# A change to a kernel

A Trainium2 kernel in raw Bass. Each change is traced through the code before it is run; then its result is given, and at the end why.

## The inputs

From the reference program:

~~~python
D_MODEL = 1024
BATCH = 1
SEQ = 256
DEPTH = 1
EPS = 1e-5
HYENA_WIDTH = D_MODEL // 2
SHORT_CONV = 3
FILTER_EMB_DIM = 17
FILTER_BANDS = (FILTER_EMB_DIM - 1) // 2
FILTER_HIDDEN = 64
DECAY_TARGET = 1e-2
FAST_DECAY_PCT = 0.3
SLOW_DECAY_PCT = 1.5
ATTN_HEADS = 4
ATTN_HEAD_DIM = 64
ATTN_V_DIM = 2 * ATTN_HEAD_DIM
ATTN_WIDTH = ATTN_HEADS * ATTN_V_DIM
Q_BLOCK = 128
N_BRANCHES = 2
IN_COLS = 3 * HYENA_WIDTH + 3 * ATTN_WIDTH + N_BRANCHES * D_MODEL
N_EXPERTS = 32
TOP_K = 4
D_EXPERT = D_MODEL
SWIGLU_LIMIT = 7.0
SWIGLU_ALPHA = 1.702
EXPERT_BLOCK = 256
kernel_name = "hybrid_hyena_diffattn_moe_adaln"
~~~

The reference program's inputs, by name, type and shape:

~~~text
x: float32 [1, 256, 1024]
c: float32 [1, 1024]
w_ada: float32 [1, 1024, 6144]
b_ada: float32 [1, 6144]
norm_mix_g: float32 [1, 1024]
w_in: float32 [1, 1024, 5120]
b_in: float32 [1, 5120]
hy_conv_w: float32 [1, 3, 1536]
hy_conv_b: float32 [1, 1536]
filt_w1: float32 [1, 17, 64]
filt_b1: float32 [1, 64]
filt_w2: float32 [1, 64, 64]
filt_b2: float32 [1, 64]
filt_w3: float32 [1, 64, 64]
filt_b3: float32 [1, 64]
filt_w4: float32 [1, 64, 1024]
filt_freq: float32 [1, 64]
hy_d_skip: float32 [1, 512]
lambda_qk: float32 [1, 4, 64]
attn_subln_g: float32 [1, 128]
w_hy_out: float32 [1, 512, 1024]
w_attn_out: float32 [1, 512, 1024]
w_mix_out: float32 [1, 1024, 1024]
norm_ffn_g: float32 [1, 1024]
w_router: float32 [1, 1024, 32]
b_router: float32 [1, 32]
w_gate_up: float32 [1, 32, 1024, 2048]
b_gate_up: float32 [1, 32, 2048]
w_down: float32 [1, 32, 1024, 1024]
b_down: float32 [1, 32, 1024]
final_norm_g: float32 [1024]
~~~

## The kernel

This version passes the check below. Parts that the changes do not touch are left out, as marked.

~~~python
import math
from contextlib import ExitStack
import concourse.bass as bass
from concourse import mybir
F32 = mybir.dt.float32
I32 = mybir.dt.int32
U32 = mybir.dt.uint32
ALU = mybir.AluOpType
ACT = mybir.ActivationFunctionType
AX = mybir.AxisListType
P = 128
D = 1024
L = 256
TT = L // P
KD = D // P
HW = 512
CT = HW // P
HEADS = 4
E = 32
# ... lines 20 to 22 left out
ITEMS = 48
EXTRA = ITEMS - E
EPS = 1e-5
LAM_INIT = 0.2
SLOPES = [2.0 ** (-8.0 * (h + 1) / HEADS) for h in range(HEADS)]
# ... lines 28 to 38 stand in the diff
    f = np.arange(L)
    ang = 2.0 * np.pi * np.outer(t, f) / (2 * L)
    dft = np.concatenate([np.cos(ang), np.sin(ang)], axis=1)
    dft[:, L] = np.cos(np.pi * t)
    wt = np.full(2 * L, 2.0)
    wt[0] = wt[L] = 1.0
    inv = (dft * wt[None, :] / (2 * L)).T
    tl = np.linspace(0.0, 1.0, L, dtype=np.float32)[:, None]
    w = (np.float32(2.0 * math.pi) * np.arange(L, dtype=np.float32)[:, None] / np.float32(L)).astype(np.float32)
    fr = np.linspace(1e-4, 7, 8, dtype=np.float32)[None, :]
# ... lines 49 to 56 stand in the diff
    put("ident", np.eye(P))
    put("tri", (r[:, None] < r[None, :]).astype(np.float32))
    put("iota", r[None, :])
    put("ones", 1.0)
    put("lane", r[:, None])
    put("lane32", r[:, None] % E)
    put("odd", 1 + 2 * np.arange(8)[None, :])
    put("quad", (r[:, None] % E == np.arange(E)[None, :]).astype(np.float32))
    put("item", np.arange(ITEMS)[None, :])
# ... lines 66 to 73 stand in the diff
        top = [0]
        def region(name, words):
            regions[name] = (top[0], words)
            top[0] += words
        for name, words in (
                ("ring", 24576), ("dft", 1024), ("inv", 1024), ("qm", 2048), ("ur", 12 * 258), ("uc", 3072),
                ("kf", 2560), ("x", 2048), ("adr", 1536), ("on", 512), ("xn", 2048), ("ht", 2048),
                ("kt", 1024), ("ve", 1024), ("sc", 1024), ("at", 512), ("ab", 512),
                ("g1b", 1024), ("g2b", 1024), ("gub", 1024),
                ("tab", TABW), ("prm", 128), ("prmT", 128), ("lam", 256), ("bv", 512), ("br", 32),
                ("cs", 256), ("mask", 128), ("actT2", 512), ("modc", 48), ("tiny", 1040)):
# ... lines 85 to 87 left out
        ps = ctx.enter_context(nc.psum_tensor("ps", [P, 8, 512], F32))
        def at(name, off=0, words=None):
            o, w = regions[name]
            words = w - off if words is None else words
            assert off + words <= w, name
            return arena[:, o + off:o + off + words]
        def tab(name):
            o, w = TAB[name]
            return at("tab", o, w)
# ... lines 97 to 99 left out
        ident, tri, iota, ones, lane = tab("ident"), tab("tri"), tab("iota"), tab("ones"), tab("lane32")
        dist = tab("dist").rearrange("p (q k) -> p q k", q=TT)
        ring = [at("ring", 4096 * s, 4096) for s in range(6)]
# ... lines 103 to 106 left out
        xn = at("xn").rearrange("p (t d) -> p t d", t=TT)
        gate_hy = at("xn").rearrange("p (c t) -> p c t", c=KD)
        hT = at("ht").rearrange("p (k t) -> p k t", k=KD)
# ... lines 110 to 112 left out
        merged = at("ht").rearrange("p (c t) -> p c t", c=KD)
        ucv = at("uc").rearrange("p (c t) -> p c t", c=12)
        x0T, x1T, vT = ucv[:, 0:4], ucv[:, 4:8], ucv[:, 8:12]
        y_hyT, y_atT = x0T, x1T
        gate_at = [ucv[:, 8 + i, :] if i < 4 else at("ur", 2048 + 256 * (i - 4), 256) for i in range(KD)]
        w4 = at("ur", 0, 1024)
# ... lines 119 to 125 stand in the diff
        dft = at("dft").rearrange("p (t f) -> p t f", t=TT)
        inv = at("inv").rearrange("p (f t) -> p f t", f=4)
        qT = at("qm", 0, 1024).rearrange("p (h t) -> p h t", h=HEADS)
        kT = at("kt").rearrange("p (h t) -> p h t", h=HEADS)
        ve = at("ve").rearrange("p (t e) -> p t e", t=TT)
        sc = [at("sc", 512 * j, 512).rearrange("p (c k) -> p c k", c=2) for j in range(2)]
        flat = [at("sc", 512 * j, 512) for j in range(2)]
        ab = [at("ab", 256 * j, 256) for j in range(2)]
        aT = [at("at", 256 * j, 256).rearrange("p (k q) -> p k q", k=TT) for j in range(2)]
# ... lines 135 to 141 stand in the diff
        modc = at("modc").rearrange("p (g q j) -> p g q j", g=3, q=4)
        gate1B, gate2B = at("g1b"), at("g2b")
        gs2 = lambda k: modc[:, 2, k // 4, k % 4:k % 4 + 1]
        sh2 = lambda k: modc[:, 1, 2 + k // 4, k % 4:k % 4 + 1]
        x1 = at("xn").rearrange("p (t d) -> p t d", t=TT)
# ... lines 147 to 152 left out
        ss, rs, ss4 = tiny(2), tiny(2), tiny(4)
        lamcol, lam2, negm, sums, rinv, rlam = tiny(1), tiny(2), tiny(4), tiny(4), tiny(4), tiny(2)
# ... lines 155 to 161 left out
        which = tiny(8).rearrange("p (k t) -> p k t", k=TOPK)
# ... lines 163 to 170 left out
        ef = tiny(ITEMS)
        ohI = tiny(ITEMS + 2)
# ... lines 173 to 180 left out
        mixed_gate, squares = tab("dist"), at("kf", 2024, 512)
        GT = oh_words
        hTp = at("ht", 0, 1024).rearrange("p (k s) -> p k s", k=KD)
# ... lines 184 to 187 left out
        actT = tab("dist").rearrange("p (j s) -> p j s", j=4)
# ... lines 189 to 191 left out
        mask = at("mask").rearrange("p (i s) -> p i s", i=2)
        fin = at("xn").rearrange("p (t d) -> p t d", t=TT)
        zT = at("sc", 0, 256)
# ... lines 195 to 208 stand in the diff
            u_ps u_sb v_sb vT_rdy vt_ps vt_sb V_ps Y_rdy yT_ps yhy_rdy lam_a lam_e
            s_ps s_sb negm_rdy exp_done a_rdy aT_ps aT_sb o_ps o_sq on_rdy oT_ps oT_sb
            rb_ps rb_sb pj_ps pj_sb gat_rdy mix_ps x1_rdy out0_done x1_sq  x1T_ps bc_sb x1T_dve x1T_act exc_sb
            log_ps top_rdy top_exp m_rdy rank_ps cnt_ps cnt_sb ex_ps g_all gt_ps gt_sb tables sel0_rdy m01_rdy ga0_act ga0_dve
# ... lines 213 to 215 left out
        S = {n: sem(n) for n in names}
        s_front = [sem(f"front_in{j}") for j in range(6)]
# ... lines 218 to 230 left out
        def sig(eng, ins, name, value):
            ins.then_inc(S[name], 1)
            eng.wait_ge(S[name], value)
        w_ada, w_in = a["w_ada"], a["w_in"]
        ada_after = {1: (1, 0), 3: (1, 1), 4: (2, 0), 5: (2, 1)}
        blocks = [("ada", 0, j) for j in range(4)]
        for j in range(6):
            blocks.append(("in", j, 0))
            if j in ada_after:
                g, pair = ada_after[j]
# ... lines 241 to 252 stand in the diff
                return a["w_attn_out"][0].rearrange("(k p) n -> p k n", p=P)
            rows = a["w_mix_out"][0, 512 * i:512 * (i + 1), :]
            return rows.rearrange("(k p) (h n) -> h p k n", p=P, h=2) if i else rows.rearrange("(k p) n -> p k n", p=P)
        def block_view(b):
            kind = b[0]
            if b == ("mix", 1, 0):
                return ring[where[b] % 6].rearrange("p (h k n) -> p h k n", h=2, k=4)
            k = {"ada": 2, "in": 8, "hy": 4, "att": 4, "mix": 4}[kind]
# ... lines 261 to 266 stand in the diff
        NS = len(slots)
        A0, DA, B0, DB, PAIR = 0, NJ, NJ + NC, 2 * NJ + NC, 2 * (NJ + NC)
# ... lines 269 to 271 left out
        uses_before = [sum(n % NS == k for n in range(PAIR * FIXED)) for k in range(NS)]
# ... lines 273 to 282 left out
        fgB = slots[fixed_slot[1]][:, 0:D]
# ... lines 284 to 286 left out
        def _(sp):
            def wait_used(b):
                kind, i, j = b
                if kind == "ada":
                    sp.wait_ge(S["ada_used"], 4 * i + j + 1)
                elif kind == "in":
                    sp.wait_ge(S["u_ps"], 2 * i + 2)
                elif kind == "mix":
# ... lines 295 to 323 stand in the diff
                    .rearrange("o p n -> p (o n)")
                sp.dma_start(dst, src).then_inc(landed, 16)
            def down(place_, expert, c):
                dst, landed, _ = place_
                src = w_dn[expert, c] if isinstance(expert, int) else w_dn[bass.ds(expert, 1), c]\
                    .rearrange("o p n -> p (o n)")
                sp.dma_start(dst, src).then_inc(landed, 16)
# ... lines 331 to 343 left out
            sp.wait_ge(S["pj_sb"], KD)
# ... lines 345 to 348 left out
            dst, landed, _ = place(0, B0 + 3)
            sp.wait_ge(S["mix_ps"], 3)
            sp.dma_start(dst[:, 0:2048], w_gu[1, 3][:, 0:2048]).then_inc(landed, 16)
            wait_used(blocks[-1])
            sp.dma_start(dst[:, 2048:4096], w_gu[1, 3][:, 2048:4096]).then_inc(landed, 16)
# ... lines 354 to 389 left out
            first_again, landed, _ = place(0, DB + 1)
# ... lines 391 to 396 left out
            sp.wait_ge(S["tables"], 2)
            n_pairs = sp.value_load(table_i[0:1, 48:49], min_val=E // 2, max_val=ITEMS // 2)
            with sp.Fori(FIXED, n_pairs) as p:
                looped_pair(p, expert_of(p * 2), expert_of(p * 2 + 1))
            q = sp.value_load(table_i[0:1, 49:50], min_val=E // 2 - 1, max_val=ITEMS // 2 - 1)
            sp.wait_ge(S["consumed"], used(q, NJ))
            sp.dma_start(fgB, a["final_norm_g"][:].partition_broadcast(P)).then_inc(S["fg_in"], 16)
            for n, h in enumerate((1, 0)):
                sp.wait_ge(S["fin_rdy"], n + 1)
                sp.dma_start(out[0, P:2 * P, 512 * h:512 * (h + 1)], fin[:, 1, 512 * h:512 * (h + 1)])\
                    .then_inc(S["out_done"], 16)
            sp.wait_ge(S["out0_done"], 16 * 2)
# ... lines 409 to 415 stand in the diff
            nc.gpsimd.memset(uraw[:, :, 257:258], 0.0).then_inc(S["pad_zero"], 1)
        @block.tensor
        def _(pe):
            mm = pe.matmul
# ... lines 420 to 446 stand in the diff
                for q in range(4):
                    last = mm(ps[32 * q:32 * q + 32, b, :], ones[:, 0:32], w[:, 0, q * 512:(q + 1) * 512],
                              start=(pair == 0), stop=(pair == 1))
                last.then_inc(S["ada_used"], 2)
            def ada_cols(g, b):
# ... lines 452 to 494 stand in the diff
                if n >= 3:
                    m = n - 3
                    if m in (10, 11):
                        pe.wait_ge(S["v_sb"], m - 9)
                    else:
                        pe.wait_ge(S["u_sb"], m + 1 if m < 10 else m - 1)
                b = n % 3
                if blk == 5:
                    for k in range(KD):
                        last = mm(bank(b), hT[:, k, half * P:(half + 1) * P], w[:, k, :],
                                  start=(k == 0), stop=(k == KD - 1))
# ... lines 506 to 519 stand in the diff
                    ada_pair(g, 5 + g, pair)
            pe.wait_ge(S["vT_rdy"], 1)
            for t in range(TT):
                for c in range(CT):
                    last = pe.transpose(bank(3 + t, 128, c * 128), vT[:, c, t * P:(t + 1) * P], ident)
                last.then_inc(S["vt_ps"], 1)
            unit(12)
            pe.wait_ge(S["vt_sb"], 2)
            unit(13)
            pe.wait_ge(S["ada1_sb"], 1)
            pe.wait_ge(S["ada2_sb"], 1)
            for f in range(4):
                for t in range(TT):
                    last = mm(bank(4 + f), dft[:, t, f * P:(f + 1) * P], vtc[:, t, :],
# ... lines 534 to 550 left out
            pe.wait_ge(S["inv_in"], 16)
# ... lines 552 to 570 left out
            def attention_gate(i):
                m = i // 2
                if i % 2 == 0:
                    if m == 1:
                        pe.wait_ge(S["mc_sb"], 3)
# ... lines 576 to 586 left out
            def router_bias():
                pe.wait_ge(S["mc_sb"], 3)
                pe.wait_ge(S["wr_in"], 16)
# ... lines 590 to 596 left out
            ada_cols(1, 1).then_inc(S["mc_ps"], 1)
            pe.wait_ge(S["ada2_sb"], 2)
            ada_cols(2, 2).then_inc(S["mc_ps"], 1)
# ... lines 600 to 638 left out
            mix = [front_in(("mix", i, 0)) for i in range(2)]
# ... lines 640 to 671 left out
            residual_turned(0, range(KD)).then_inc(S["x1T_ps"], 1)
# ... lines 673 to 685 left out
            residual_turned(1, range(4, KD)).then_inc(S["x1T_ps"], 1)
            router(0, range(4, KD)).then_inc(S["log_ps"], 1)
# ... lines 688 to 690 left out
            router(1, range(4, KD)).then_inc(S["log_ps"], 1)
# ... lines 692 to 721 left out
            def expert_sums():
                pe.wait_ge(S["cnt_sb"], 2)
                mm(bank(1, 48, 384), cntT2[0:E, :], tri[0:E, 0:48], start=True, stop=True).then_inc(S["ex_ps"], 1)
# ... lines 725 to 879 left out
            pe.wait_ge(S["tables"], 2)
            n_pairs = pe.value_load(table_i[0:1, 48:49], min_val=E // 2, max_val=ITEMS // 2)
# ... lines 882 to 888 left out
                scattered(t, h, True).then_inc(S["sc_part"], 1)
        @block.scalar
# ... lines 891 to 926 stand in the diff
            act.dma_start(at("br"), a["b_router"][0].partition_broadcast(P)).then_inc(S["br_in"], 16)
            act.dma_start(inv, a["t_inv"].rearrange("(f p) t -> p f t", p=P)).then_inc(S["inv_in"], 16)
# ... lines 929 to 944 stand in the diff
                    src = ps[:, n % 3, c * 256:(c + 1) * 256]
                    i = 2 * n + c
                    if n < 6:
                        last = A(uraw[:, i, 1:257], src, ACT.Identity, bias=col(C_BHY + i))
                    elif n < 8:
                        h = i - 12
                        last = A(qT[:, h, :], src, ACT.Identity, bias=col(C_BQ + h))
                    elif n < 10:
                        last = A(kT[:, i - 16, :], src, ACT.Identity, bias=col(C_BK + i - 16))
                    else:
                        last = A(gate_hy[:, i - 24, :], src, ACT.Sigmoid, bias=col(C_BG + i - 24))
                last.then_inc(S["u_sb"], 1)
            act.wait_ge(S["pad_zero"], 2)
            for n in range(10):
                evacuate(n)
            for t in range(TT):
                act.wait_ge(S["vt_ps"], t + 1)
                A(vtc[:, t, :], ps[:, 3 + t, :], ACT.Copy).then_inc(S["vt_sb"], 1)
# ... lines 963 to 971 left out
            for j in range(2 * HEADS):
                act.wait_ge(S["negm_rdy"], j + 1)
                for c in range(2):
                    last = A(sc[j % 2][:, c, :], sc[j % 2][:, c, :], ACT.Exp, scale=0.125,
                             bias=negm[:, 2 * (j % 2) + c:2 * (j % 2) + c + 1],
# ... lines 977 to 981 left out
                if j % 2:
# ... lines 983 to 986 left out
                    for c in range(2):
                        last = A(gate_at[2 * m + c], ps[:, m % 3, c * 256:(c + 1) * 256], ACT.Identity,
                                 bias=col(C_BG + 8 + 2 * m + c))
                    last.then_inc(S["u_sb"], 1)
                if j in (4, 7):
# ... lines 992 to 995 left out
                    A(at("bv"), ps[:, 6 + t, :], ACT.Square).then_inc(S["o_sq"], 1)
            for n, g in enumerate((at("uc", 2048, 1024), at("ur", 2048, 1024))):
                act.wait_ge(S["u_sb"], 16 + 2 * n)
                A(g, g, ACT.Sigmoid).then_inc(S["gat_rdy"], 1)
# ... lines 1000 to 1010 left out
            def columns_in(t, half):
                act.wait_ge(S["x1T_ps"], 1 + t + half * t)
                A(hT[:, 4 * half:4 * half + 4, t * P:(t + 1) * P],
                  ps[:, 5, :].rearrange("p (k t) -> p k t", k=4), ACT.Copy).then_inc(S["x1T_act"], 1)
# ... lines 1015 to 1027 left out
            A(gexp, gexp, ACT.Exp).then_inc(S["top_exp"], 1)
            def sigmoid(i):
                act.wait_ge(S["g_rdy"], i + 1)
                A(s_sb, g_sb, ACT.Sigmoid, scale=1.702).then_inc(S["sig_rdy"], 1)
            def act_copy(i, dst=actT):
                act.wait_ge(S["tr_done"], i + 1)
                A(dst.rearrange("p j s -> p (j s)"), ps[:, 7, :], ACT.Copy).then_inc(S["actT_rdy"], 1)
            def gathered_half(p, half):
                act.wait_ge(S["ga_done"], p * 2 + (half + 3))
                for kk in range(4):
                    k = 4 * half + kk
                    last = A(hTp[:, k, :], ps[:, 7 - half, kk * P:(kk + 1) * P], ACT.Identity,
                             scale=gs2(k), bias=sh2(k))
# ... lines 1041 to 1044 left out
            def pair_of(p):
# ... lines 1046 to 1048 left out
                if isinstance(p, int) and p == 0:
                    act.wait_ge(S["gt_ps"], 1)
                    A(GT[64:64 + E, :], ps[0:E, 6, 0:256], ACT.Copy).then_inc(S["gt_sb"], 1)
# ... lines 1052 to 1062 left out
            act.wait_ge(S["tables"], 2)
# ... lines 1064 to 1079 left out
        def _(v):
# ... lines 1081 to 1093 left out
            def rstd_start(dst, src, n):
                w = dst.shape[1]
                m = nwt[:, 0:w]
                step(V.tensor_scalar(m, src, 1.0 / n, EPS, ALU.mult, ALU.add))
                step(V.tensor_scalar(dst.bitcast(I32), m.bitcast(I32), -0.5, float(0x5F3759DF), ALU.mult, ALU.add))
            def rstd_round(dst, done=None):
                w = dst.shape[1]
                m, t = nwt[:, 0:w], nwt[:, 4:4 + w]
                step(V.scalar_tensor_tensor(t, dst, -0.5, dst, ALU.mult, ALU.mult))
                step(V.tensor_tensor(t, t, m, ALU.mult))
                last = V.scalar_tensor_tensor(dst, t, 1.5, dst, ALU.add, ALU.mult)
# ... lines 1105 to 1107 left out
                    last.then_inc(done, 1)
            def rstd(dst, src, n, done=None):
                rstd_start(dst, src, n)
# ... lines 1111 to 1118 stand in the diff
                step(V.tensor_scalar(turns[0:64, :], ang[0:64, :], 1.0 / TWO_PI, magic, ALU.mult, ALU.add))
                step(V.tensor_scalar(turns[0:64, :], turns[0:64, :], -magic, None, ALU.add))
                for part in (6.28125, 0.0019350051879882812, 3.019915981956753e-07):
# ... lines 1122 to 1130 stand in the diff
            cb = at("on", 0, 8)
            step(V.tensor_tensor(cb, at("cs", 0, 8), prmT[:, C_C:C_C + 8], ALU.mult))
            sig(v, V.tensor_copy(cs, cb.unsqueeze(2).to_broadcast([P, KD, 32])), "silu_c", 1)
# ... lines 1134 to 1193 stand in the diff
                        if j % 2 == 0 and kk == 0:
                            total = w[:, 0, :]
                            ins = V.tensor_scalar(total, total, c, None, ALU.mult)
                        else:
                            ins = V.scalar_tensor_tensor(total, w[:, kk, :], c, total, ALU.mult, ALU.add)
                        if j % 2 and kk:
# ... lines 1200 to 1202 left out
            for i in range(12):
# ... lines 1204 to 1206 left out
                wcol = lambda j: col(C_W + 12 * j + i)
# ... lines 1208 to 1215 left out
            v.wait_ge(S["bv_in"], 16)
# ... lines 1217 to 1269 left out
            def head_turned(t):
                v.wait_ge(S["oT_ps"], t + 1)
                V.tensor_scalar(y_atT[:, :, t * P:(t + 1) * P], ps[:, 3, :].rearrange("p (h q) -> p h q", h=HEADS),
                                col(C_SG), 1.0 - LAM_INIT, ALU.mult, ALU.mult).then_inc(S["oT_sb"], 1)
# ... lines 1274 to 1284 left out
            for j in range(1, 2 * HEADS):
# ... lines 1286 to 1291 left out
                if j == 1:
                    gs_cols = at("modc", 32, KD).unsqueeze(2).to_broadcast([P, KD, E])
                    v.wait_ge(S["rb_ps"], 1)
                    v.wait_ge(S["br_in"], 16)
# ... lines 1296 to 1318 left out
            def rows_of(p):
                src = ohI[:, bass.ds(p * 2, 2)] if not isinstance(p, int) else ohI[:, 2 * p:2 * p + 2]
                V.tensor_copy(mask, src.unsqueeze(2).to_broadcast([P, 2, SLOTS])).then_inc(S["mask_rdy"], 1)
# ... lines 1322 to 1379 left out
            def blocks_beyond(dst, cnt, tmp, signal=None):
                step(V.tensor_scalar(dst, cnt, 64.0, None, ALU.is_gt))
                for n, edge in enumerate((128.0, 192.0)):
                    step(V.tensor_scalar(tmp, cnt, edge, None, ALU.is_gt))
                    ins = V.tensor_tensor(dst, dst, tmp, ALU.add)
# ... lines 1385 to 1391 left out
                step(V.tensor_tensor(tmpe, exc[:, 0:E], tab("item")[:, 0:E], ALU.subtract))
# ... lines 1393 to 1396 left out
                step(V.tensor_tensor(wrk, wrk, wide(tab("item")[:, 0:E]), ALU.add))
# ... lines 1398 to 1408 left out
            def select(st):
                for k in range(TOPK):
                    for t in range(TT):
# ... lines 1412 to 1414 left out
                        else:
                            ins = V.scalar_tensor_tensor(Sel[:, t, :], iota, s, Sel[:, t, :], ALU.is_equal, ALU.add)
# ... lines 1417 to 1423 left out
            def weigh(st):
                for k in range(TOPK):
                    for t in range(TT):
                        dst = Wt if k == 0 else Wtmp
# ... lines 1428 to 1471 left out
                step(V.tensor_scalar(tmpe[:, 0:8], tab("odd"), exc[:, 40:41], None, ALU.is_le))
                step(V.tensor_reduce(pairs_f[:, 0:1], tmpe[:, 0:8], AX.X, ALU.add))
                step(V.tensor_scalar(pairs_f[:, 0:1], pairs_f[:, 0:1], float(E // 2), None, ALU.add))
                sig(v, V.tensor_copy(table_i[0:1, 0:ITEMS], ef[0:1, :]), "tables", 1)
                for n in range(1, 3):
                    step(V.tensor_scalar(pairs_f[:, n:n + 1], pairs_f[:, 0:1], -float(n), None, ALU.add))
                sig(v, V.tensor_copy(table_i[0:1, 48:51], pairs_f[0:1, 0:3]), "tables", 2)
# ... lines 1479 to 1526 left out
            v.wait_ge(S["tables"], 2)
# ... lines 1528 to 1542 left out
            step(V.tensor_tensor(ss, halves[:, :, 0], halves[:, :, 1], ALU.add))
            rstd(rs, ss, D, S["fin_rs"])
            v.wait_ge(S["fin_rs"], 1)
            V.scalar_tensor_tensor(fin[:, 1, 512:1024], ps[:, 3, :], rs[:, 1:2], fgB[:, 512:1024], ALU.mult, ALU.mult)\
                .then_inc(S["fin_rdy"], 1)
            V.tensor_scalar(fin[:, 1, 0:512], fin[:, 1, 0:512], rs[:, 1:2], None, ALU.mult).then_inc(S["fin_rdy"], 1)
def kernel(**inputs):
    import numpy as np
    import concourse.bacc as bacc
# ... lines 1552 to 1563 stand in the diff
    out = nc.dram_tensor("out_0", (1, L, D), F32, kind="ExternalOutput").ap()
    build(nc, aps, out)
    r = run_bass_kernel_spmd(nc, [arrays], core_ids=[0])
    return r.results[0]["out_0"]
~~~

## The check

Each version is built for the chip and then run in the instruction-level simulator with its race detector on. The run must end, and the outputs must be finite and agree with the reference within bounds. A version can fail by a data race, a semaphore race, a deadlock, NaN or inf, wrong values, a read of memory that it has not written, or a refusal by the build. The simulator fills memory that was never written with NaN and refuses most reads of bytes that still belong to an earlier tile.

## Change 1, to the kernel above

~~~diff
--- before.py
+++ after.py
@@ -28,11 +28,17 @@
 TWO_PI = 2.0 * math.pi
 TAB = {}
 _at = 0
-for _name, _w in (("ident", P), ("tri", P), ("iota", P), ("ones", P), ("lane", 1), ("lane32", 1), ("odd", 8), ("quad", E),
-                  ("item", ITEMS), ("dist", TT * L)):
+for _name, _w in (("ident", P), ("ones", P), ("lane", 1), ("lane32", 1), ("odd", 8), ("quad", E), ("item", ITEMS),
+                  ("tri", P), ("iota", P), ("dist", TT * L)):
     TAB[_name] = (_at, _w)
     _at += _w
 TABW = _at
+TAB1 = TAB["tri"][0]
+C_C, C_BHY, C_BQ, C_BK, C_BG, C_W, C_CB, C_DS, C_SG, C_F, C_BA, C_GM, C_ROW = \
+    0, 8, 20, 24, 28, 44, 80, 92, 96, 97, 101, 117, 125
+PACKED = ("c", "hy_conv_w", "hy_conv_b", "hy_d_skip", "attn_subln_g", "norm_mix_g", "filt_b1", "filt_b2", "filt_b3",
+          "filt_freq", "t_z", "filt_w1", "filt_w2", "filt_w3")
+FILT = (("z", L), ("w1", 64), ("w2", 64), ("w3", 64))
 def host_tables():
     import numpy as np
     t = np.arange(L)
@@ -49,8 +55,6 @@
     z = np.concatenate([tl, np.cos(fr * w), -np.sin(fr * w)], axis=1)
     deltas = np.linspace(math.log(1e-2) / 1.5, math.log(1e-2) / 0.3, HW, dtype=np.float32)
     decay = np.exp(-tl * np.abs(deltas))
-    back = decay.copy()
-    back[0] = 0.0
     tab = np.zeros((P, TABW), np.float32)
     put = lambda n, v: tab.__setitem__((slice(None), slice(TAB[n][0], TAB[n][0] + TAB[n][1])), v)
     r = np.arange(P)
@@ -66,8 +70,36 @@
     dist = np.abs(np.arange(L)[:, None] - np.arange(L)[None, :]).reshape(TT, P, L)
     put("dist", dist.transpose(1, 0, 2).reshape(P, TT * L))
     c = lambda a: np.ascontiguousarray(a, np.float32)
-    return {"t_small": tab, "t_dft": c(dft), "t_inv": c(inv), "t_z": c(z.T),
-            "t_decay": c(np.stack([decay, back]))}
+    by_rows = lambda a: a.reshape(TT, P, HW).transpose(1, 0, 2).reshape(P, TT * HW)
+    return {"t_small": c(tab[:, :TAB1]), "t_late": c(tab[:, TAB1:]), "t_dft": c(by_rows(dft)), "t_inv": c(inv), "t_z": c(z.T),
+            "t_decay": c(by_rows(decay))}
+def columns(v):
+    import numpy as np
+    cols = np.zeros((P, P), np.float32)
+    def put(c, rows):
+        rows = rows.reshape(-1, P)
+        cols[:, c:c + len(rows)] = rows.T
+    put(C_C, v["c"])
+    put(C_BHY, v["b_in"][0, 0:2560])
+    put(C_BG, v["b_in"][0, 3072:5120])
+    put(C_W, v["hy_conv_w"])
+    put(C_CB, v["hy_conv_b"])
+    put(C_DS, v["hy_d_skip"])
+    put(C_SG, v["attn_subln_g"])
+    put(C_BA, v["b_ada"][0, 0:2048])
+    put(C_GM, v["norm_mix_g"])
+    for i, name in enumerate(("filt_b1", "filt_b2", "filt_b3", "filt_freq")):
+        cols[0:64, C_F + i] = v[name][0]
+    cols[1:, C_ROW] = 1.0
+    return cols
+def filter_pack(v):
+    import numpy as np
+    pack = np.zeros((64, sum(w for _, w in FILT)), np.float32)
+    pack[0:17, 0:L] = v["t_z"]
+    pack[0:17, L:L + 64] = v["filt_w1"][0]
+    pack[:, L + 64:L + 128] = v["filt_w2"][0]
+    pack[:, L + 128:L + 192] = v["filt_w3"][0]
+    return pack
 def build(nc, a, out):
     with ExitStack() as ctx:
         regions = {}
@@ -119,7 +151,7 @@
         kplus = at("ur", 1024, 1024).rearrange("p (t c) -> p t c", t=TT)
         kback = at("on")
         kminus = at("uc", 2048, 1024).rearrange("p (t c) -> p t c", t=TT)
-        decay = at("uc", 0, 2048).rearrange("p (s t c) -> p s t c", s=2, t=TT)
+        decay = at("uc", 0, 1024).rearrange("p (t c) -> p t c", t=TT)
         kA = at("kf", 0, 1024).rearrange("p (f c) -> p f c", f=2)
         kN = at("kf", 1024, 512)
         kB = at("kf", 1536, 1024).rearrange("p (f c) -> p f c", f=2)
@@ -135,7 +167,7 @@
         on = at("on")
         adr = [at("adr", 512 * g, 512) for g in range(3)]
         gain = at("at")
-        prm, prmT = at("prm"), at("prmT")
+        prmT = at("prmT")
         cs = at("cs").rearrange("p (k r) -> p k r", k=KD)
         wr = at("lam").rearrange("p (k e) -> p k e", k=KD)
         wr_scaled = at("cs").rearrange("p (k e) -> p k e", k=KD)
@@ -195,14 +227,13 @@
         w1, w2, w3 = at("sc", 256, 64), at("sc", 320, 64), at("sc", 384, 64)
         hid = at("qm", 0, 256)
         ang, turns = at("kt", 0, 256), at("kt", 256, 256)
-        C_C, C_BHY, C_BQ, C_BK, C_BG, C_W, C_CB, C_DS, C_SG, C_F = 0, 8, 20, 24, 28, 44, 80, 92, 96, 97
         def col(c, p0=0, p1=P):
             return prmT[p0:p1, c:c + 1]
         def sem(name):
             return ctx.enter_context(nc.semaphore(name))
-        names = """tab_in x_in prm_in filt_in decay_in dft_in inv_in ada_in lam_in bv_in br_in wr_in gain_in
+        names = """tab_in late_in x_in prm_in filt_in w4_in ada_half decay_in dft_in inv_in ada_in lam_in bv_in br_in wr_in gain_in
             gub_in bd_in fg_in out_done bd_sb
-            prm_zero  pad_zero prmT_ps prmT_sb sig_c silu_c
+            pad_zero sig_c silu_c
             f1_ps f2_ps f3_ps f4_ps ang_1 ang_2 ang_3 hid_1 hid_2 hid_3 filt_sb
             weighted x_sq xn_rdy xT_ps ada_used ada0_sb ada1_sb ada2_sb mc_ps
             mc_sb h1_sb h1_act kA_ps kN_ps kB_ps kA_sb kf_done
@@ -241,12 +272,14 @@
                 blocks += [("ada", g, 2 * pair), ("ada", g, 2 * pair + 1)]
         blocks += [("in", j, 0) for j in range(6, 10)] + [("hy", 0, 0), ("att", 0, 0), ("mix", 0, 0), ("mix", 1, 0)]
         where = {b: n for n, b in enumerate(blocks)}
+        def front_count(b):
+            return 16 * (where[b] // 6 + 1 + (b == ("mix", 1, 0)))
         def block_source(b):
             kind, i, j = b
             if kind == "ada":
-                return w_ada[0, 256 * j:256 * (j + 1), 2048 * i:2048 * (i + 1)].rearrange("(k p) n -> p k n", p=P)
+                return w_ada[i, j]
             if kind == "in":
-                return w_in[0, :, 512 * i:512 * (i + 1)].rearrange("(k p) n -> p k n", p=P)
+                return w_in[i]
             if kind == "hy":
                 return a["w_hy_out"][0].rearrange("(k p) n -> p k n", p=P)
             if kind == "att":
@@ -261,6 +294,7 @@
             return ring[where[b] % 6].rearrange("p (k n) -> p k n", k=k)
         w_gu, w_dn = a["w_gate_up"], a["w_down"]
         in8, in9, hy, att, mix0, mix1 = (ring[where[b] % 6] for b in blocks[-6:])
+        front_words = lambda b: ring[where[b] % 6] if b[0] in ("ada", "in") else block_view(b)
         slots = [in8, span("dft", 0, 4096), in9, span("kt", 0, 4096), hy, att, span("ur", 4096, 4096), span("ur", 0, 4096),
                  mix0, mix1, span("x", 0, 4096)]
         HALVED = 9
@@ -295,29 +329,24 @@
                     sp.wait_ge(S["mix_ps"], 1 if i == 0 else 5)
                 else:
                     sp.wait_ge(S["pj_ps"], KD)
-            sp.dma_start(at("tab"), a["t_small"]).then_inc(S["tab_in"], 16)
-            sp.wait_ge(S["prm_zero"], 1)
-            rows = lambda v: v.rearrange("(r n) -> r n", n=P)
-            pieces = [(C_C, 8, rows(a["c"][0])), (C_BHY, 20, rows(a["b_in"][0, 0:2560])),
-                      (C_BG, 16, rows(a["b_in"][0, 3072:5120])),
-                      (C_W, 36, a["hy_conv_w"][0].rearrange("j (r n) -> (j r) n", n=P)), (C_CB, 12, rows(a["hy_conv_b"][0])),
-                      (C_DS, 4, rows(a["hy_d_skip"][0])), (C_SG, 1, a["attn_subln_g"])]
-            for r0, n, src in pieces:
-                sp.dma_start(prm[r0:r0 + n, :], src).then_inc(S["prm_in"], 16)
-            for r, name in ((C_F, "filt_b1"), (C_F + 1, "filt_b2"), (C_F + 2, "filt_b3"), (C_F + 3, "filt_freq")):
-                sp.dma_start(prm[r:r + 1, 0:64], a[name]).then_inc(S["prm_in"], 16)
+            sp.dma_start(prmT, a["t_cols"]).then_inc(S["prm_in"], 16)
+            tables = {0: (at("tab", 0, TAB1), a["t_small"], "tab_in"), 1: (at("uc", 0, 1024), a["t_decay"], "decay_in"),
+                      3: (at("dft"), a["t_dft"], "dft_in"), 4: (at("tab", TAB1, TABW - TAB1), a["t_late"], "late_in")}
             for n, b in enumerate(blocks):
                 if n >= 6:
                     wait_used(blocks[n - 6])
                 if b == ("mix", 1, 0):
                     for h in range(2):
                         sp.dma_start(block_view(b)[:, h, :, :], block_source(b)[h]).then_inc(s_front[n % 6], 16)
+                elif b == ("ada", 0, 3):
+                    for h in range(2):
+                        sp.dma_start(front_words(b)[:, 2048 * h:2048 * (h + 1)], block_source(b)[:, 2048 * h:2048 * (h + 1)])\
+                            .then_inc(s_front[n % 6] if h else S["ada_half"], 16)
                 else:
-                    sp.dma_start(block_view(b), block_source(b)).then_inc(s_front[n % 6], 16)
-                if n == 0:
-                    sp.dma_start(decay, a["t_decay"].rearrange("s (t p) c -> p s t c", p=P)).then_inc(S["decay_in"], 16)
-                elif n == 2:
-                    sp.dma_start(dft, a["t_dft"].rearrange("(t p) f -> p t f", p=P)).then_inc(S["dft_in"], 16)
+                    sp.dma_start(front_words(b), block_source(b)).then_inc(s_front[n % 6], 16)
+                if n in tables:
+                    dst, src, name = tables[n]
+                    sp.dma_start(dst, src).then_inc(S[name], 16)
             def gate_up(place_, expert, j):
                 dst, landed, _ = place_
                 src = w_gu[expert, j] if isinstance(expert, int) else w_gu[bass.ds(expert, 1), j]\
@@ -409,7 +438,6 @@
             sp.wait_ge(S["out_done"], 16 * 2)
         @block.gpsimd
         def _(pool):
-            nc.gpsimd.memset(prm, 0.0).then_inc(S["prm_zero"], 1)
             pool.wait_ge(S["filt_sb"], TT)
             pool.wait_ge(S["kB_ps"], 2)
             nc.gpsimd.memset(uraw[:, :, 0:1], 0.0).then_inc(S["pad_zero"], 1)
@@ -420,27 +448,25 @@
             def bank(b, n=512, o=0):
                 return ps[:, b, o:o + n]
             def front_in(b):
-                n = where[b]
-                pe.wait_ge(s_front[n % 6], 16 * (n // 6 + 1) + 16 * (b == ("mix", 1, 0)))
+                pe.wait_ge(s_front[where[b] % 6], front_count(b))
                 return block_view(b)
-            pe.wait_ge(S["tab_in"], 16)
-            pe.wait_ge(S["prm_in"], 16 * 11)
-            pe.transpose(bank(3, 128), prm, ident).then_inc(S["prmT_ps"], 1)
-            pe.wait_ge(S["filt_in"], 16 * 5)
+            pe.wait_ge(S["filt_in"], 16)
             mm(ps[0:64, 0, 0:256], w1[0:17, :], zT[0:17, :], start=True, stop=True).then_inc(S["f1_ps"], 1)
             pe.wait_ge(S["hid_1"], 1)
             mm(ps[0:64, 1, 0:256], w2[0:64, :], hid[0:64, :], start=True, stop=True).then_inc(S["f2_ps"], 1)
-            pe.wait_ge(S["hid_2"], 1)
-            mm(ps[0:64, 2, 0:256], w3[0:64, :], hid[0:64, :], start=True, stop=True).then_inc(S["f3_ps"], 1)
-            def ada_first(b, js):
-                for j in js:
-                    w = front_in(("ada", 0, j))
-                    for kk in range(2):
-                        k = 2 * j + kk
-                        for q in range(4):
-                            last = mm(ps[32 * q:32 * q + 32, b, :], cs[:, k, :], w[:, kk, q * 512:(q + 1) * 512],
-                                      start=(k == 0), stop=(k == KD - 1))
-                    last.then_inc(S["ada_used"], 1)
+            def ada_first(b, j):
+                w = block_view(("ada", 0, j))
+                n = where[("ada", 0, j)]
+                for kk in range(2):
+                    if j == 3 and kk == 0:
+                        pe.wait_ge(S["ada_half"], 16)
+                    else:
+                        pe.wait_ge(s_front[n % 6], 16)
+                    k = 2 * j + kk
+                    for q in range(4):
+                        last = mm(ps[32 * q:32 * q + 32, b, :], cs[:, k, :], w[:, kk, q * 512:(q + 1) * 512],
+                                  start=(k == 0), stop=(k == KD - 1))
+                last.then_inc(S["ada_used"], 1)
             def ada_pair(g, b, pair):
                 pe.wait_ge(S["weighted"], 2 * (g - 1) + pair + 1)
                 w = block_view(("ada", g, 2 * pair))
@@ -452,43 +478,42 @@
                 for j in range(4):
                     last = pe.transpose(bank(b, 128, j * 128), adr[g][:, j * P:(j + 1) * P], ident)
                 return last
+            turned_in = (1, 2, 4, 5)
             def rows_turned(ks):
                 for k in ks:
                     for t in range(TT):
-                        last = pe.transpose(bank(k // 2, 128, (k % 2) * 256 + t * 128), xn[:, t, k * P:(k + 1) * P],
+                        last = pe.transpose(bank(turned_in[k // 2], 128, (k % 2) * 256 + t * 128), xn[:, t, k * P:(k + 1) * P],
                                             ident)
                 return last
             pe.wait_ge(S["silu_c"], 1)
-            pe.wait_ge(S["prmT_sb"], 1)
-            ada_first(3, (0,))
+            ada_first(3, 0)
+            pe.wait_ge(S["hid_2"], 1)
+            mm(ps[0:64, 2, 0:256], w3[0:64, :], hid[0:64, :], start=True, stop=True).then_inc(S["f3_ps"], 1)
+            ada_first(3, 1)
             pe.wait_ge(S["hid_3"], 1)
-            for s in range(2):
-                for t in range(TT):
+            pe.wait_ge(S["w4_in"], 16)
+            for t in range(TT):
+                for s in range(2):
                     mm(bank(4 + 2 * s + t), hid[0:64, t * P:(t + 1) * P], w4[0:64, s * HW:(s + 1) * HW],
                        start=True, stop=True).then_inc(S["f4_ps"], 1)
-            ada_first(3, (1,))
+            pe.wait_ge(S["tab_in"], 16)
             pe.wait_ge(S["xn_rdy"], 1)
-            rows_turned(range(6))
-            ada_first(3, (2,))
-            pe.wait_ge(S["dft_in"], 16)
-            pe.wait_ge(S["filt_sb"], TT)
+            rows_turned(range(4))
+            ada_first(3, 2)
+            pe.wait_ge(S["filt_sb"], 1)
+            rows_turned((4, 5))
+            pe.wait_ge(S["filt_sb"], 2)
+            rows_turned((6, 7)).then_inc(S["xT_ps"], 1)
+            ada_first(3, 3)
             def spectrum(b, f0, taps):
                 for t in range(TT):
                     last = mm(bank(b), dft[:, t, f0:f0 + P], taps[:, t, :], start=(t == 0), stop=(t == TT - 1))
                 return last
+            pe.wait_ge(S["dft_in"], 16)
             spectrum(6, 0, kplus)
+            pe.wait_ge(S["ada0_sb"], 1)
+            ada_cols(0, 3).then_inc(S["mc_ps"], 1)
             spectrum(7, 128, kplus).then_inc(S["kA_ps"], 1)
-            ada_first(3, (3,))
-            spectrum(4, 256, kplus).then_inc(S["kN_ps"], 1)
-            pe.wait_ge(S["ada0_sb"], 2)
-            ada_cols(0, 5).then_inc(S["mc_ps"], 1)
-            rows_turned((6, 7)).then_inc(S["xT_ps"], 1)
-            pe.wait_ge(S["mc_sb"], 1)
-            spectrum(5, 256, kminus).then_inc(S["kB_ps"], 1)
-            pe.wait_ge(S["kA_sb"], 1)
-            spectrum(6, 384, kminus).then_inc(S["kB_ps"], 1)
-            pe.wait_ge(S["h1_sb"], 1)
-            pe.wait_ge(S["h1_act"], 1)
             def unit(n):
                 blk, half = n // 2, n % 2
                 w = front_in(("in", blk, 0))
@@ -506,14 +531,25 @@
                 else:
                     for c in range(2):
                         cc = 2 * half + c
-                        for k in range(KD):
+                        for kk in range(KD):
+                            k = kk // 2 + 4 * (kk % 2) if n == 0 else kk
+                            if n == 0 and c == 0:
+                                pe.wait_ge(S["h1_act" if kk % 2 else "h1_sb"], kk // 2 + 1)
                             last = mm(bank(b, 256, c * 256), w[:, k, cc * P:(cc + 1) * P], hT[:, k, :],
-                                      start=(k == 0), stop=(k == KD - 1))
+                                      start=(kk == 0), stop=(kk == KD - 1))
                 last.then_inc(S["u_ps"], 1)
-            for blk in range(6):
+            unit(0)
+            pe.wait_ge(S["mc_sb"], 1)
+            spectrum(3, 256, kplus).then_inc(S["kN_ps"], 1)
+            pe.wait_ge(S["kA_sb"], 1)
+            spectrum(6, 256, kminus).then_inc(S["kB_ps"], 1)
+            spectrum(7, 384, kminus).then_inc(S["kB_ps"], 1)
+            unit(1)
+            pe.wait_ge(S["late_in"], 16)
+            for blk in range(1, 6):
                 unit(2 * blk)
                 unit(2 * blk + 1)
-                if blk == 0:
+                if blk == 1:
                     pe.wait_ge(S["kf_done"], 1)
                 if blk in ada_after:
                     g, pair = ada_after[blk]
@@ -891,36 +927,42 @@
         def _(act):
             A = nc.scalar.activation
             step = Steps(act, S["act_step"])
-            for dst, name in ((zT[0:17, :], a["t_z"]), (w1[0:17, :], a["filt_w1"][0]), (w2[0:64, :], a["filt_w2"][0]),
-                              (w3[0:64, :], a["filt_w3"][0]), (w4[0:64, :], a["filt_w4"][0])):
-                act.dma_start(dst, name).then_inc(S["filt_in"], 16)
+            act.dma_start(at("sc", 0, 448)[0:64, :], a["t_filt"]).then_inc(S["filt_in"], 16)
             act.dma_start(x, a["x"][0].rearrange("(t p) d -> p t d", p=P)).then_inc(S["x_in"], 16)
-            for q in range(4):
-                act.dma_start(adr[0][32 * q:32 * q + 32, :], a["b_ada"][0, 512 * q:512 * (q + 1)].partition_broadcast(32))\
-                    .then_inc(S["gain_in"], 16)
-            for r0, name in ((0, "norm_ffn_g"), (64, "norm_mix_g")):
-                for h in range(2):
-                    act.dma_start(gain[r0 + 32 * h:r0 + 32 * h + 32, :],
-                                  a[name][0, 512 * h:512 * (h + 1)].partition_broadcast(32)).then_inc(S["gain_in"], 16)
-            act.dma_start(at("lam"), a["lambda_qk"][0].rearrange("a b -> (a b)").partition_broadcast(P))\
-                .then_inc(S["lam_in"], 16)
+            act.dma_start(w4[0:64, :], a["filt_w4"][0]).then_inc(S["w4_in"], 16)
             def bias_rows(g):
                 for q in range(4):
                     o = g * 2048 + q * 512
                     act.dma_start(adr[g][32 * q:32 * q + 32, :], a["b_ada"][0, o:o + 512].partition_broadcast(32))\
                         .then_inc(S["ada_in"], 16)
-            act.wait_ge(S["prmT_sb"], 1)
+            act.wait_ge(S["prm_in"], 16)
             sig(act, A(at("cs", 0, 8), prmT[:, C_C:C_C + 8], ACT.Sigmoid), "sig_c", 1)
             def sine(n):
                 act.wait_ge(S[f"ang_{n}"], 1)
                 A(hid[0:64, :], ang[0:64, :], ACT.Sin).then_inc(S[f"hid_{n}"], 1)
-            for n in range(1, 4):
-                sine(n)
+            sine(1)
             act.wait_ge(S["x_in"], 16)
             for t in range(TT):
                 A(xn[:, t, :], x[:, t, :], ACT.Square, accum_out=ss[:, t:t + 1]).then_inc(S["x_sq"], 1)
+            sine(2)
+            sine(3)
+            act.wait_ge(S["mc_sb"], 1)
+            act.wait_ge(S["xT_ps"], 1)
+            for k in range(KD // 2, KD):
+                A(hT[:, k, :], ps[:, k // 2 + 2, (k % 2) * 256:(k % 2) * 256 + 256], ACT.Identity,
+                  scale=modc[:, 0, 2 + k // 4, k % 4:k % 4 + 1], bias=modc[:, 0, k // 4, k % 4:k % 4 + 1])\
+                    .then_inc(S["h1_act"], 1)
+            act.wait_ge(S["kA_ps"], 1)
+            step(A(kA[:, 0, :], ps[:, 6, :], ACT.Copy))
+            step(A(kN, ps[:, 6, :], ACT.Copy))
+            sig(act, A(kA[:, 1, :], ps[:, 7, :], ACT.Copy), "kA_sb", 1)
+            act.dma_start(at("lam"), a["lambda_qk"][0].rearrange("a b -> (a b)").partition_broadcast(P))\
+                .then_inc(S["lam_in"], 16)
             bias_rows(1)
             bias_rows(2)
+            for h in range(2):
+                act.dma_start(gain[32 * h:32 * h + 32, :],
+                              a["norm_ffn_g"][0, 512 * h:512 * (h + 1)].partition_broadcast(32)).then_inc(S["gain_in"], 16)
             act.dma_start(at("bv"), a["b_in"][0, 2560:3072].partition_broadcast(P)).then_inc(S["bv_in"], 16)
             for b in range(2):
                 act.dma_start(sel_bias[E * b:E * b + E, :], a["b_gate_up"][0, :, D * b:D * (b + 1)]).then_inc(S["gub_in"], 16)
@@ -929,16 +971,6 @@
             act.wait_ge(S["lam_a"], 1)
             sig(act, A(lam2, lam2, ACT.Exp), "lam_e", 1)
             act.dma_start(wr, a["w_router"][0].rearrange("(k p) e -> p k e", p=P)).then_inc(S["wr_in"], 16)
-            act.wait_ge(S["kA_ps"], 1)
-            step(A(kA[:, 0, :], ps[:, 6, :], ACT.Copy))
-            step(A(kN, ps[:, 6, :], ACT.Copy))
-            sig(act, A(kA[:, 1, :], ps[:, 7, :], ACT.Copy), "kA_sb", 1)
-            act.wait_ge(S["mc_sb"], 1)
-            act.wait_ge(S["xT_ps"], 1)
-            for k in range(KD // 2, KD):
-                last = A(hT[:, k, :], ps[:, k // 2, (k % 2) * 256:(k % 2) * 256 + 256], ACT.Identity,
-                         scale=modc[:, 0, 2 + k // 4, k % 4:k % 4 + 1], bias=modc[:, 0, k // 4, k % 4:k % 4 + 1])
-            last.then_inc(S["h1_act"], 1)
             def evacuate(n):
                 act.wait_ge(S["u_ps"], n + 1)
                 for c in range(2):
@@ -1111,8 +1143,6 @@
                 rstd_round(dst)
                 rstd_round(dst)
                 rstd_round(dst, done)
-            v.wait_ge(S["prmT_ps"], 1)
-            sig(v, V.tensor_copy(prmT, ps[:, 3, 0:128]), "prmT_sb", 1)
             def angle(n, src):
                 step(V.tensor_scalar(ang[0:64, :], src, col(C_F + n - 1, 0, 64), col(C_F + 3, 0, 64), ALU.add, ALU.mult))
                 magic = 1.5 * 2.0 ** 23
@@ -1122,9 +1152,7 @@
                     step(V.scalar_tensor_tensor(ang[0:64, :], turns[0:64, :], -part, ang[0:64, :], ALU.mult, ALU.add))
                 pi = 3.1415925
                 V.tensor_scalar(ang[0:64, :], ang[0:64, :], pi, -pi, ALU.min, ALU.max).then_inc(S[f"ang_{n}"], 1)
-            v.wait_ge(S["tab_in"], 16)
-            step(V.tensor_copy(ef[:, 0:E], tab("item")[:, 0:E]))
-            step(V.tensor_scalar(ohI[:, 0:E], ef[:, 0:E], lane, None, ALU.is_equal))
+            v.wait_ge(S["prm_in"], 16)
             v.wait_ge(S["f1_ps"], 1)
             angle(1, ps[0:64, 0, 0:256])
             v.wait_ge(S["sig_c"], 1)
@@ -1134,60 +1162,69 @@
             v.wait_ge(S["hid_1"], 1)
             v.wait_ge(S["f2_ps"], 1)
             angle(2, ps[0:64, 1, 0:256])
+            v.wait_ge(S["x_sq"], TT)
+            rstd(rs, ss, D)
             v.wait_ge(S["hid_2"], 1)
             v.wait_ge(S["f3_ps"], 1)
             angle(3, ps[0:64, 2, 0:256])
-            v.wait_ge(S["lam_in"], 16)
-            lam = at("lam").rearrange("p (a b d) -> p a b d", a=2, b=2)
-            lprod = at("on", 8, 128).rearrange("p (a d) -> p a d", a=2)
-            step(V.tensor_tensor(lprod, lam[:, :, 0, :], lam[:, :, 1, :], ALU.mult))
-            sig(v, V.tensor_reduce(lam2, lprod, AX.X, ALU.add), "lam_a", 1)
-            v.wait_ge(S["x_sq"], TT)
-            rstd(rs, ss, D)
             step(V.tensor_scalar(xn[:, 0, :], x[:, 0, :], rs[:, 0:1], None, ALU.mult))
             V.tensor_scalar(xn[:, 1, :], x[:, 1, :], rs[:, 1:2], None, ALU.mult).then_inc(S["xn_rdy"], 1)
-            v.wait_ge(S["f4_ps"], 4)
             v.wait_ge(S["decay_in"], 16)
             for t in range(TT):
-                step(V.tensor_tensor(kminus[:, t, :], ps[:, 4 + t, :], decay[:, 0, t, :], ALU.mult))
-                step(V.tensor_tensor(kback, ps[:, 6 + t, :], decay[:, 1, t, :], ALU.mult))
+                v.wait_ge(S["f4_ps"], 2 * t + 2)
+                step(V.tensor_tensor(kminus[:, t, :], ps[:, 4 + t, :], decay[:, t, :], ALU.mult))
+                if t == 0:
+                    step(V.scalar_tensor_tensor(kback, ps[:, 6 + t, :], col(C_ROW), decay[:, t, :], ALU.mult, ALU.mult))
+                else:
+                    step(V.tensor_tensor(kback, ps[:, 6 + t, :], decay[:, t, :], ALU.mult))
                 step(V.tensor_tensor(kplus[:, t, :], kminus[:, t, :], kback, ALU.add))
                 sig(v, V.tensor_tensor(kminus[:, t, :], kminus[:, t, :], kback, ALU.subtract), "filt_sb", t + 1)
             def ada_rows(g, b, gains):
                 v.wait_ge(S["ada_used"], 4 * g + 4)
-                v.wait_ge(S["gain_in" if g == 0 else "ada_in"], 16 * 8)
+                v.wait_ge(S["ada_in"], 16 * 8)
                 sig(v, V.tensor_tensor(adr[g], ps[:, b, :], adr[g], ALU.add), f"ada{g}_sb", 1)
                 if gains is not None:
                     r = slice(gains, gains + 64)
-                    v.wait_ge(S["gain_in"], 16 * 8)
+                    v.wait_ge(S["gain_in"], 16 * 2)
                     sig(v, V.scalar_tensor_tensor(adr[g][r, :], adr[g][r, :], 1.0, gain[r, :], ALU.add, ALU.mult),
                         f"ada{g}_sb", 2)
             def ada_columns(g, b):
                 v.wait_ge(S["mc_ps"], g + 1)
                 src = ps[:, b, :].rearrange("p (j q r) -> p q j r", j=4, q=4)[:, :, :, 0]
                 sig(v, V.tensor_copy(modc[:, g, :, :], src), "mc_sb", g + 1)
-            def modulated(shift, scale):
-                for k in range(KD // 2):
-                    last = V.tensor_scalar(hT[:, k, :], ps[:, k // 2, (k % 2) * 256:(k % 2) * 256 + 256],
-                                           scale(k), shift(k), ALU.mult, ALU.add)
-                return last
-            ada_rows(0, 3, 64)
-            ada_columns(0, 5)
+            v.wait_ge(S["ada_used"], 4)
+            V.tensor_copy(adr[0], ps[:, 3, :]).then_inc(S["ada0_sb"], 1)
+            v.wait_ge(S["mc_ps"], 1)
+            mod0 = ps[:, 3, :].rearrange("p (j q r) -> p q j r", j=4, q=4)[:, :, :, 0]
+            step(V.tensor_tensor(modc[:, 0, :, :], mod0, prmT[:, C_BA:C_BA + 16].rearrange("p (q j) -> p q j", q=4), ALU.add))
+            sig(v, V.scalar_tensor_tensor(modc[:, 0, 2:4, :], modc[:, 0, 2:4, :], 1.0,
+                                          prmT[:, C_GM:C_GM + 8].rearrange("p (q j) -> p q j", q=2), ALU.add, ALU.mult),
+                "mc_sb", 1)
             v.wait_ge(S["xT_ps"], 1)
-            mc = lambda g, i: modc[:, g, i // 4, i % 4:i % 4 + 1]
-            modulated(lambda k: mc(0, k), lambda k: mc(0, 8 + k)).then_inc(S["h1_sb"], 1)
+            for k in range(KD // 2):
+                V.tensor_scalar(hT[:, k, :], ps[:, 1 + k // 2, (k % 2) * 256:(k % 2) * 256 + 256], modc[:, 0, 2, k:k + 1],
+                                modc[:, 0, 0, k:k + 1], ALU.mult, ALU.add).then_inc(S["h1_sb"], 1)
+            v.wait_ge(S["tab_in"], 16)
+            step(V.tensor_copy(ef[:, 0:E], tab("item")[:, 0:E]))
+            step(V.tensor_scalar(ohI[:, 0:E], ef[:, 0:E], lane, None, ALU.is_equal))
+            v.wait_ge(S["lam_in"], 16)
+            lam = at("lam").rearrange("p (a b d) -> p a b d", a=2, b=2)
+            lprod = at("on", 8, 128).rearrange("p (a d) -> p a d", a=2)
+            step(V.tensor_tensor(lprod, lam[:, :, 0, :], lam[:, :, 1, :], ALU.mult))
+            sig(v, V.tensor_reduce(lam2, lprod, AX.X, ALU.add), "lam_a", 1)
+            v.wait_ge(S["late_in"], 16)
             v.wait_ge(S["kA_sb"], 1)
             v.wait_ge(S["kN_ps"], 1)
-            step(V.tensor_copy(kN[0:1, :], ps[0:1, 4, :]))
+            step(V.tensor_copy(kN[0:1, :], ps[0:1, 3, :]))
             v.wait_ge(S["kB_ps"], 1)
-            step(V.tensor_copy(kB[:, 0, :], ps[:, 5, :]))
+            step(V.tensor_copy(kB[:, 0, :], ps[:, 6, :]))
             step(V.memset(kB[0:1, 0, :], 0.0))
             v.wait_ge(S["kB_ps"], 2)
-            sig(v, V.tensor_copy(kB[:, 1, :], ps[:, 6, :]), "kf_done", 1)
+            sig(v, V.tensor_copy(kB[:, 1, :], ps[:, 7, :]), "kf_done", 1)
             def weigh_pair(g, pair):
                 for j in (2 * pair, 2 * pair + 1):
                     n = where[("ada", g, j)]
-                    v.wait_ge(s_front[n % 6], 16 * (n // 6 + 1))
+                    v.wait_ge(s_front[n % 6], front_count(("ada", g, j)))
                     w = block_view(("ada", g, j))
                     for kk in range(2):
                         c = cs[:, 2 * j + kk, 0:1]
@@ -1552,12 +1589,19 @@
     from concourse.bass_utils import run_bass_kernel_spmd
     nc = bacc.Bacc("TRN2", target_bir_lowering=False, num_devices=1, dynamic_dma_scratch_size=1024)
     arrays, aps = {}, {}
-    for name, value in list(inputs.items()) + list(host_tables().items()):
-        v = np.asarray(value)
+    given = {name: np.asarray(value) for name, value in list(inputs.items()) + list(host_tables().items())}
+    given["t_cols"], given["t_filt"] = columns(given), filter_pack(given)
+    for name in PACKED:
+        del given[name]
+    for name, v in given.items():
         if name == "w_gate_up":
             v = v[0].reshape(E, 4, 2, P, 2 * FE).transpose(0, 1, 3, 2, 4).reshape(E, 4, P, 4 * FE)
         elif name == "w_down":
             v = v[0].reshape(E, 2, 4, P, D).transpose(0, 1, 3, 2, 4).reshape(E, 2, P, 4 * D)
+        elif name == "w_ada":
+            v = v[0].reshape(4, 2, P, 3, 2048).transpose(3, 0, 2, 1, 4).reshape(3, 4, P, 4096)
+        elif name == "w_in":
+            v = v[0].reshape(KD, P, 10, 512).transpose(2, 1, 0, 3).reshape(10, P, 4096)
         v = np.ascontiguousarray(v)
         arrays["in_" + name] = v
         aps[name] = nc.dram_tensor("in_" + name, v.shape, mybir.dt.from_np(v.dtype), kind="ExternalInput").ap()
~~~

### Trace

1. The hunks in order.
- TAB: "tri" and "iota" move behind "item"; `TAB1`; the `C_*` constants become global and gain C_BA, C_GM, C_ROW.
- Host: t_small is split, t_late added, `t_dft` and `t_decay` stored by rows; `columns` and `filter_pack` are new.
- `decay` shrinks to uc 0:1024; `prm` is dropped.
- Semaphores: late_in, w4_in, ada_half added; prm_zero, prmT_ps, prmT_sb removed.
- SP: `front_count`, `front_words`, fewer loads, ("ada",0,3) in two halves.
- Pool: the prm memset goes.
- PE: `turned_in` banks 1, 2, 4, 5; f4 order; kN in bank 3, kB in 6 and 7; unit(0) interleaved; kf_done wait at blk 1.
- ACT: one filter load, later small loads, h1_act counted per k.
- V: order changed, modulation of g=0 from PSUM plus column biases, counted h1_sb.
- Kernel entry: PACKED deleted; w_ada and w_in relaid.

2. Table layout. Widths before "tri" are 128+128+1+1+8+32+48 = 346, so TAB1 = 346. The rest is 128+128+512 = 768. "dist" starts at 602, where it also started before (512+2+8+32+48). The two loads meet at 346 without overlap. PE uses ident after `pe.wait_ge(S["tab_in"], 16)`; `ones` is used later still. tri is read by PE in expert_sums, behind `pe.wait_ge(S["late_in"], 16)`. V waits on both semaphores before item and before iota.

3. Columns. c takes 0:8, the first 2560 biases 8:28, the gates 28:44, conv_w 44:80, conv_b 80:92, skip 92:96, subln 96, filters 97:101, b_ada 101:117, norm_mix 117:125, row flag 125. All fit in 128. `put` transposes rows of 128, which is what the PE transpose of prm produced. conv_w reshaped gives (j r) order, matching `C_W + 12 * j + i`. V and ACT both wait prm_in 16, now a single DMA.

4. Filter pack. 256+64+64+64 = 448 words lands on sc 0:448: zT at 0, w1 at 256, w2 at 320, w3 at 384. These offsets match the views. Rows 17 to 63 of z and w1 are zero and unread. The f1 matmul waits filt_in 16; w4 has its own w4_in, waited for before f4.

5. Weight layouts. w_ada (1024,6144) becomes axes (4,2,P,3,2048), transposed to (3,4,P,2,2048). `w_ada[i, j]` then holds row 256j+128k+p at word 2048k, matching the k=2 view. w_in becomes (10,P,8,512), matching k=8. dft and decay by rows give p,(t,f), matching both views.

6. Ring counts. n=0..3 are the g=0 blocks, 4 and 5 in0 and in1, 6 and 7 ada(1,0),(1,1). For n=3 the first half increments ada_half and the second s_front[3], so s_front[3] still reaches 16. kk=0 reads words 0:2048 after ada_half, kk=1 the rest after s_front[3]. Could n=9 refill slot 3 early? SP waits ada_used ≥ 4, which follows both PE waits. A late one, mix1 with n=25: slot 1 gets 16 for each of n=1,7,13,19 and 32 for 25, total 96; `front_count` gives 16*(4+1+1) = 96.

7. Filter phase handshakes. PE: f1 (bank 0), hid_1, f2 (bank 1), silu_c, ada 0, hid_2, f3 (bank 2), ada 1, hid_3, f4. V: f1, angle 1, sig_c, silu_c, hid_1, f2, angle 2, x_sq, rstd, hid_2, f3, angle 3, xn. ACT: sig_c, sine 1, squares, sine 2, sine 3. V's x_sq wait needs only ACT's sine 1 and x_in, so no cycle. hid is overwritten only after f2_ps or f3_ps led V to raise the next ang. ACT writes squares into xn before x_sq; V overwrites after `v.wait_ge(S["x_sq"], TT)`.

8. f4 order. t=0 gives banks 4 and 6, count 2; t=1 gives 5 and 7, count 4. V waits 2t+2 and reads 4+t and 6+t. For t=0, kback is multiplied by col(C_ROW), zero at partition 0 only, equal to the old back[0]=0. That instruction has one PSUM tensor, one SBUF tensor and a pointer scalar, within the one-PSUM-input rule of the Trainium skill's PSUM page.

9. Turned rows. k=0..3 go to banks 1 and 2; their last readers, angles 2 and 3, precede xn_rdy on V with steps between. k=4,5 go to bank 4 after filt_sb 1, whose signal follows the bank 4 and 6 reads. Does this collide with V on t=1? That pass reads banks 5 and 7. k=6,7 go to bank 5 after filt_sb 2. Readers: V uses 1+k//2 (1,1,2,2), ACT k//2+2 (4,4,5,5). Both agree with turned_in.

10. Bank 3. Four ada blocks accumulate there, with start only at k=0 on each quadrant. Nothing else writes bank 3 between. V copies it to adr[0] after ada_used 4, raising ada0_sb 1; PE transposes back into bank 3 only after that. V reads mod0 and raises mc_sb after its two operations; kN's `pe.wait_ge(S["mc_sb"], 1)` guards the overwrite. V then reads ps[0:1,3] after kN_ps. The later vt transposes in bank 3 wait vT_rdy, raised by V's convolution after that read.

11. Modulation values. Transposed column j*128+32q is chunk 512q+128j+p, and column C_BA+4q+j holds that bias. Scales are q=2,3; (s+1)*g uses GM column 4(q-2)+j. V takes scale [0,2,k] and shift [0,0,k]; ACT takes [0,3,k-4] and [0,1,k-4]. The result is the old formula with the bias added after the transpose.

12. Banks 6 and 7. The kA spectra follow filt_sb 2 and dft_in. ACT copies bank 6 twice and bank 7 once, then kA_sb. PE waits kA_sb before kB into 6 and 7. V copies both and raises kf_done. ada_pair(1,6,0) comes after the kf_done wait at blk 1, since ada_after has no entry for 0. Thus moving that wait is harmless.

13. unit(0). For c=0, k runs 0,4,1,5,2,6,3,7; even kk waits h1_sb kk//2+1 and odd kk h1_act kk//2+1, matching V's and ACT's order. At kk=7 all eight have landed, so c=1 needs no wait. Unit(1) in bank 1 and unit(2) in bank 2 follow the h1_sb 4 wait. The second start in bank 0 clears bits of a finished group only.

14. Deadlock question: V waits lam_in before kA_sb, and ACT loads lam only after kA_sb. ACT needs mc_sb and xT_ps, then kA_ps. PE reaches kA_ps needing only ada0_sb, which V raised earlier; V's h1 work precedes its lam wait. ACT then issues lam and waits lam_a, which V gives. pad_zero needs kB_ps 2; PE reaches it after unit(0), kN and kA_sb, none of which needs evacuation. Unit(3) first waits u_sb 1, obtainable by then. The cycle is absent.

15. Aliases. uraw covers w4 and kplus; Pool waits filt_sb 2 and kB_ps 2. kN, the last reader of kplus, was issued earlier, and matmuls complete in program order by the Trainium skill's tensor page. kminus lies in uc, rewritten by V only after its kB_ps 2 wait. lprod reuses `on` after kback's last read was signalled. wr overwrites lam after lam_a.

16. Small counts. ada_in is 8 DMAs, waited at 128. gain_in is 2 DMAs, waited at 32, rows 0:64. mc_ps and mc_sb stay g+1. Uses of removed names such as `mc`, or of deleted inputs, in omitted lines cannot be seen; the printed lines show none.

17. No fault was found. The riskiest access is kN written into bank 3 right after mod0, closed by `pe.wait_ge(S["mc_sb"], 1)`; next is bank 4 reuse, closed by filt_sb 1. The forecast is a pass, with some doubt left by omitted lines.

Verdict before the run: it passes the check (chance of passing: 87 in 100).

### Result

The version passed the check. It also gave the right result on a Trainium2 chip.

## Why change 1 passed

A near version failed with a semaphore race:

~~~text
SemaphoreRace: PE (I-714) waits for semaphore $234 front_in3 >= 16, which can be met by SP (I-58) (incremented it to 16) and also by SP (I-59) (incremented it to 32): on hardware the wait may pass after either.
~~~

From that version to this one:

~~~diff
--- before.py
+++ after.py
@@ -232,5 +232,5 @@
         def sem(name):
             return ctx.enter_context(nc.semaphore(name))
-        names = """tab_in late_in x_in prm_in filt_in w4_in decay_in dft_in inv_in ada_in lam_in bv_in br_in wr_in gain_in
+        names = """tab_in late_in x_in prm_in filt_in w4_in ada_half decay_in dft_in inv_in ada_in lam_in bv_in br_in wr_in gain_in
             gub_in bd_in fg_in out_done bd_sb
             pad_zero sig_c silu_c
@@ -273,8 +273,6 @@
         blocks += [("in", j, 0) for j in range(6, 10)] + [("hy", 0, 0), ("att", 0, 0), ("mix", 0, 0), ("mix", 1, 0)]
         where = {b: n for n, b in enumerate(blocks)}
-        HALVES = (("ada", 0, 3), ("mix", 1, 0))
         def front_count(b):
-            n = where[b]
-            return 16 * (n // 6 + 1 + sum(where[h] % 6 == n % 6 and where[h] <= n for h in HALVES))
+            return 16 * (where[b] // 6 + 1 + (b == ("mix", 1, 0)))
         def block_source(b):
             kind, i, j = b
@@ -344,5 +342,5 @@
                     for h in range(2):
                         sp.dma_start(front_words(b)[:, 2048 * h:2048 * (h + 1)], block_source(b)[:, 2048 * h:2048 * (h + 1)])\
-                            .then_inc(s_front[n % 6], 16)
+                            .then_inc(s_front[n % 6] if h else S["ada_half"], 16)
                 else:
                     sp.dma_start(front_words(b), block_source(b)).then_inc(s_front[n % 6], 16)
@@ -461,6 +459,8 @@
                 n = where[("ada", 0, j)]
                 for kk in range(2):
-                    if kk == 0 or ("ada", 0, j) in HALVES:
-                        pe.wait_ge(s_front[n % 6], 16 * (kk + 1))
+                    if j == 3 and kk == 0:
+                        pe.wait_ge(S["ada_half"], 16)
+                    else:
+                        pe.wait_ge(s_front[n % 6], 16)
                     k = 2 * j + kk
                     for q in range(4):
~~~

The place most likely to break is the split load of ("ada", 0, 3). SP issues both halves back to back, and PE starts on the first before the second is needed. In the near version both halves incremented `s_front[n % 6]`, and PE waited for `16 * (kk + 1)`. The message names that wait: PE I-714 on front_in3 >= 16 can be met by SP I-58, which brings it to 16, or by SP I-59, which brings it to 32. The Trainium skill's DMA page gives the rule: completions of two DMAs in flight on one semaphore mix, so 16 does not show that the first half has landed.

Here `.then_inc(s_front[n % 6] if h else S["ada_half"], 16)` gives each half its own count. PE waits `S["ada_half"]` for kk = 0 and `s_front[n % 6]` >= 16 for kk = 1. Slot 3's next load, n = 9, is held by ada_used >= 4, which follows both waits, so 16 has one source. The halves of ("mix", 1, 0) still share a semaphore, but no printed line waits between them: `front_count` asks for the full 96, and slot 1's four earlier loads account for 64.

The trace in hindsight. The forecast was right. Step 6 decided it: it followed the two semaphores and the n = 9 refill, though it never asked whether one semaphore could serve both halves, and step 17 ranked bank reuse as riskier. Step 14 is false in "needing only ada0_sb": `pe.wait_ge(S["dft_in"], 16)` also precedes kA_ps, as do ada_half and s_front[3] for the last ada block. Those loads depend on nothing later, so the conclusion stands. Steps 10 and 15 rested partly on left-out lines for vT_rdy and the rewriting of kminus. The pass settles, for the check, the doubt in step 16 over removed names in omitted lines; the separate chip run also gave the right result.

To carry over. When one load is split so that its first part can be used early, check that each DMA in flight has its own semaphore, or that every increment a wait does not count is ordered after that wait or after the increments it counts, or that the only wait is for the full sum of all of them.
